# Hyena and HGRN mixer followed by a product-key expert feed-forward layer

A Trainium2 kernel in Tile, and a series of changes to it. Each change is traced through the code, then its result is given.

The mixer computes a long-convolution branch and a gated recurrent branch for 512 tokens, using matmuls whose F32 operands are split into a high and a low F32R part. The expert layer scores 128 subkeys per half, keeps 16 of each, and `select` picks the best 16 of 50 candidate pairs per head. For token blocks 1 to 3, `gates_out` builds dense gate planes through one-hot matmuls into the DRAM tile `Gd`. `act_row` computes the activations of 128 expert rows at a time, and `combine` accumulates the products in the PSUM tiles `acc`; token block 0 gathers its expert rows by indirect DMA. Helpers such as `weave`, which steps generators, fix the order in which the code issues work, and the scheduler derives slots and semaphores from the recorded reads and writes of each tile.

## The inputs

The reference program's inputs, by name, type and shape:

~~~text
x: float32 [1, 512, 1024]
norm_mix_g: float32 [1, 1024]
w_in: float32 [1, 1024, 10240]
hgrn_lb_logits: float32 [2, 1024]
hgrn_norm_g: float32 [1, 128]
hyena_conv_w: float32 [1, 3, 3072]
hyena_conv_b: float32 [1, 3072]
filt_w1: float32 [1, 33, 64]
filt_b1: float32 [1, 64]
filt_freq1: float32 [1, 64]
filt_w2: float32 [1, 64, 64]
filt_b2: float32 [1, 64]
filt_freq2: float32 [1, 64]
filt_w3: float32 [1, 64, 2048]
filt_decay: float32 [1, 2048]
hyena_bias: float32 [1, 1024]
w_branch_a: float32 [1, 1024, 1024]
w_branch_b: float32 [1, 1024, 1024]
w_out: float32 [1, 1024, 1024]
norm_ffn_g: float32 [1, 1024]
peer_w_q: float32 [1, 1024, 2048]
peer_subkeys: float32 [1, 8, 2, 128, 128]
peer_u: float32 [1, 16384, 1024]
peer_v: float32 [1, 16384, 1024]
norm_final_g: float32 [1024]
~~~

## The kernel

This version passes the check below. Parts that the changes do not touch are left out, as marked.

~~~python
import math
from contextlib import ExitStack
from itertools import islice
import numpy as np
import concourse.bass as bass
import concourse.tile as tile
from concourse import mybir
F32 = mybir.dt.float32
F32R = mybir.dt.float32r
I32 = mybir.dt.int32
U32 = mybir.dt.uint32
U8 = mybir.dt.uint8
BF16 = mybir.dt.bfloat16
AF = mybir.ActivationFunctionType
ALU = mybir.AluOpType
AX = mybir.AxisListType
PSUM = bass.MemoryType.PSUM
DRAM = bass.MemoryType.DRAM
P = 128
L = 512
D = 1024
KB = D // P
TB = L // P
HEADS = 8
NK = 128
TOPK = 16
EPS = 1e-6
LEVELS = (128, 64, 32, 16, 8, 4, 2)
PAIRS = [(a, b) for a in range(TOPK) for b in range(TOPK) if (a + 1) * (b + 1) <= TOPK]
NPAIR = len(PAIRS)
NEG = -3.0e38
VEC = {}
# ... lines 33 to 38 left out
NVEC = _o
_c2 = (np.array([2 * math.pi - 6.28125], np.float32).view(np.uint32) & np.uint32(0xFFFFF000)).view(np.float32)[0]
TWO_PI = (6.28125, float(_c2), float(2 * math.pi - 6.28125 - float(_c2)))
PI_IN = float(np.float32(3.1415925))
class Ctx:
    pass
def weave(main, fill, per):
    spent = 0.0
    for c in main:
        spent += c or 0.0
        while spent >= per:
            spent -= per
            next(fill, None)
    for _ in fill:
        pass
def mixed(main, fill, n):
    for i, c in enumerate(main):
        yield c
        if i % n == n - 1:
            next(fill, None)
    yield from fill
def run(gen):
    for _ in gen:
        pass
def split(nc, hi, lo, src, eng=None):
    nc.scalar.copy(hi, src)
    return (eng or nc.vector).tensor_sub(lo, src, hi).ins
def mm3(nc, out, terms, stop=True):
    n = len(terms)
    for i, ((ah, al), (bh, bl)) in enumerate(terms):
        nc.tensor.matmul(out, ah, bh, start=(i == 0), stop=False)
        nc.tensor.matmul(out, ah, bl, start=False, stop=False)
        nc.tensor.matmul(out, al, bh, start=False, stop=(stop and i == n - 1))
def vcol(C, name, i=0, n=1):
    o, w = VEC[name]
    return C.vec[:, o + i : o + i + n]
def log_table(C, after=None):
    if after is None:
        return C.nc.scalar.preload_act_table_set("natural_log_exp_and_others").ins
    with C.tc.issue_after(after):
        return C.nc.scalar.preload_act_table_set("natural_log_exp_and_others").ins
def rstd_from(C, out, ms, scale):
    C.nc.scalar.activation(out, ms, AF.Ln, scale=scale, bias=C.eps)
    C.nc.scalar.activation(out, out, AF.Exp, scale=-0.5)
def load_w(C, src, shape, tag="", eng=None):
    nc = C.nc
    raw = C.wraw.tile(shape, F32, name="wraw" + tag)
    nc.sync.dma_start(raw, src)
    hi = C.whi.tile(shape, F32R, name="whi" + tag)
    lo = C.whi.tile(shape, F32R, name="wlo" + tag)
    split(nc, hi, lo, raw, eng)
    return hi, lo
def proj(C, src, xh, xl, eng=None):
    hi, lo = load_w(C, src, [P, KB, P], eng=eng)
    ps = C.ps_mm.tile([P, L], F32, name="ps_mm")
    mm3(C.nc, ps, [((hi[:, k], lo[:, k]), (xh[:, k], xl[:, k])) for k in range(KB)])
    return ps
def block_kernel(tc, a, stop=None):
    nc = tc.nc
    with ExitStack() as ctx:
        const = ctx.enter_context(tc.tile_pool(name="const", bufs=1))
        ident = const.tile([P, P], F32, name="ident")
        ones = const.tile([P, P], F32, name="ones")
        nc.vector.memset(ones, 1.0)
        vec = const.tile([P, NVEC], F32, name="vec")
        nc.scalar.dma_start(vec, a["vec"])
        nc.scalar.dma_start(ident, a["ident"])
        epsc = const.tile([P, 1], F32, name="epsc")
        nc.vector.memset(epsc, EPS)
        C = Ctx()
        C.nc, C.tc, C.a, C.ident, C.ones, C.vec, C.eps, C.stop = nc, tc, a, ident, ones, vec, epsc, stop
        C.outer = ctx
        dp = ctx.enter_context(tc.tile_pool(name="dram", bufs=1, space=DRAM))
        C.Gd = dp.tile([12, P, P * 32], F32, name="Gd")
        C.hd = dp.tile([L, D], F32, name="hd")
        C.kept = dp.tile([KEPT, P, ND], F32, name="kept")
# ... lines 115 to 117 left out
def mixer(C):
    nc, tc, a = C.nc, C.tc, C.a
    wctx = C.wctx = ExitStack()
    C.wraw = wctx.enter_context(tc.tile_pool(name="wraw", bufs=3))
    C.whi = wctx.enter_context(tc.tile_pool(name="whi", bufs=2))
    C.ps_mm = wctx.enter_context(tc.tile_pool(name="ps_mm", bufs=3, space=PSUM))
    C.ps_x = wctx.enter_context(tc.tile_pool(name="ps_x", bufs=5, space=PSUM))
    xctx = ExitStack()
    xp = xctx.enter_context(tc.tile_pool(name="xp", bufs=1))
    xh = xp.tile([P, KB, L], F32R, name="xh")
    xl = xp.tile([P, KB, L], F32R, name="xl")
    with tc.tile_pool(name="norm", bufs=1) as np_, tc.tile_pool(name="norm2", bufs=3) as n2:
        xT = np_.tile([P, KB, L], F32, name="xT")
        ss = C.ps_x.tile([P, L], F32, name="ps_x")
        for k in range(KB):
            nc.sync.dma_start(xT[:, k], a["xT"][:, k])
            sq = n2.tile([P, L], F32, name="sq")
            nc.scalar.activation(sq, xT[:, k], AF.Square)
            nc.tensor.matmul(ss, C.ones, sq, start=(k == 0), stop=(k == KB - 1))
        rs = np_.tile([P, L], F32, name="rs")
        rstd_from(C, rs, ss, 1.0 / D)
        for k in range(KB):
            xn = n2.tile([P, L], F32, name="xn")
# ... lines 141 to 143 left out
    branch = rctx.enter_context(tc.tile_pool(name="branch", bufs=1, side="right"))
    C.yb = mg = branch.tile([P, KB, L], F32, name="yb")
# ... lines 146 to 149 left out
    with tc.tile_pool(name="gb", bufs=1) as cp, tc.tile_pool(name="gw", bufs=4) as w2:
        yh = cp.tile([P, KB, L], F32R, name="yh")
        yl = cp.tile([P, KB, L], F32R, name="yl")
# ... lines 153 to 155 left out
        for db in range(KB + 2):
            if db < KB:
                ps = proj(C, a["w_in"][72 + db], xh, xl)
                gt = w2.tile([P, L], F32, name="gt")
# ... lines 160 to 164 left out
    ap = rctx.enter_context(tc.tile_pool(name="branch_a", bufs=1, side="right"))
    ya = ap.tile([P, KB, L], F32, name="ya")
    ga = ap.tile([P, KB, L], F32, name="ga")
# ... lines 168 to 171 left out
    with tc.tile_pool(name="yah", bufs=1, side="right") as yp:
        yh = yp.tile([P, KB, L], F32R, name="yah")
        yl = yp.tile([P, KB, L], F32R, name="yal")
# ... lines 175 to 180 left out
        wo = C.wo = C.woctx.enter_context(tc.tile_pool(name="wo", bufs=1))
        mh = wo.tile([P, KB, L], F32R, name="mgh")
        ml = wo.tile([P, KB, L], F32R, name="mgl")
        C.wos = []
        w2 = C.woctx.enter_context(tc.tile_pool(name="gwa", bufs=2))
        for db in range(KB):
            ps = proj(C, a["w_a"][db], yh, yl)
            t = w2.tile([P, L], F32, name="gt")
# ... lines 189 to 195 left out
def load_wo(C, pool, c):
    nc = C.nc
    if c % 2 == 0:
        C.wos.append((pool.tile([P, KB, 2 * P], F32R, name=f"woh{c}"), pool.tile([P, KB, 2 * P], F32R, name=f"wol{c}")))
    hi, lo = C.wos[c // 2]
    o = (c % 2) * P
    raw = C.wraw.tile([P, KB, P], F32, name="wraw")
    nc.sync.dma_start(raw, C.a["w_o"][c])
    split(nc, hi[:, :, o : o + P], lo[:, :, o : o + P], raw, nc.gpsimd if c % 2 else None)
def reverse(ap):
    step, n = ap.ap[1]
    return bass.AP(ap.tensor, ap.offset + step * (n - 1), [ap.ap[0], [-step, n]])
def hyena(C, ctx, xh, xl):
    nc, tc, a = C.nc, C.tc, C.a
    cp = ctx.enter_context(tc.tile_pool(name="hyc", bufs=1))
    w2 = ctx.enter_context(tc.tile_pool(name="hyw", bufs=2))
    HC = 256
    FH = 64
    NJ = HC // P
    H = L // 2
    def conv(dst, blk):
        ps = proj(C, a["w_in"][40 + blk], xh, xl, nc.gpsimd if blk % 2 else None)
        nc.scalar.activation(dst, ps, AF.Identity, scale=vcol(C, "cw1", blk), bias=vcol(C, "cb", blk))
        nc.vector.scalar_tensor_tensor(dst[:, 1:], ps[:, : L - 1], vcol(C, "cw0", blk), dst[:, 1:], op0=ALU.mult, op1=ALU.add)
        nc.vector.scalar_tensor_tensor(dst[:, : L - 1], ps[:, 1:], vcol(C, "cw2", blk), dst[:, : L - 1], op0=ALU.mult, op1=ALU.add)
    dft = {}
    hid2 = cp.tile([FH, L], F32, name="hid2")
    alt = cp.tile([1, H + 2], F32R, name="alt")
    altc = cp.tile([P, 1], F32R, name="altc")
    def setup(once):
        for name, w in (("ce", H + 2), ("so", H), ("co", H), ("se", H), ("coT", H), ("soT", H + 2)):
            hi = cp.tile([P, 2, w], F32R, name=name + "h")
            lo = cp.tile([P, 2, w], F32R, name=name + "l")
            for t in range(2):
                raw = once.tile([P, L], F32, name="dftraw", tag="ow", bufs=3)[:, :w]
# ... lines 231 to 233 left out
        raw = once.tile([P, L], F32, name="dftraw", tag="ow", bufs=3)
# ... lines 235 to 238 left out
        zT = w2.tile([P, L], F32, name="zT", tag="x1")[:33]
        nc.scalar.dma_start(zT, a["zT"])
        fw1 = once.tile([33, FH], F32, name="fw1")
        nc.scalar.dma_start(fw1, a["f_w1"])
        fw2 = once.tile([FH, FH], F32, name="fw2")
        nc.scalar.dma_start(fw2, a["f_w2"])
        def sine_layer(dst, ps, b, q):
            arg = once.tile([P, L], F32, name="arg", tag="ow", bufs=3)[:FH]
            kf = once.tile([P, L], F32, name="kf", tag="ow", bufs=3)[:FH]
            nc.vector.tensor_scalar(arg, ps, vcol(C, b)[:FH], vcol(C, q)[:FH], op0=ALU.add, op1=ALU.mult)
            MAGIC = 1.5 * 2.0**23
            nc.vector.tensor_scalar(kf, arg, 1.0 / (2 * math.pi), MAGIC, op0=ALU.mult, op1=ALU.add)
            nc.vector.tensor_scalar(kf, kf, -MAGIC, None, op0=ALU.add)
            for c in TWO_PI:
                nc.vector.scalar_tensor_tensor(arg, kf, -c, arg, op0=ALU.mult, op1=ALU.add)
            nc.vector.tensor_scalar(arg, arg, PI_IN, -PI_IN, op0=ALU.min, op1=ALU.max)
            nc.scalar.activation(dst, arg, AF.Sin)
        hid1 = w2.tile([P, L], F32, name="hid1", tag="vv")[:FH]
        ps = C.ps_x.tile([P, L], F32, name="ps_x")
        nc.tensor.matmul(ps[:FH], fw1, zT, start=True, stop=True)
        sine_layer(hid1, ps[:FH], "f_b1", "f_q1")
        ps = C.ps_x.tile([P, L], F32, name="ps_x")
        nc.tensor.matmul(ps[:FH], fw2, hid1, start=True, stop=True)
        sine_layer(hid2, ps[:FH], "f_b2", "f_q2")
    def ft(dst, mat, fb, src, mid=None):
        mh, ml = dft[mat]
        sl = slice(fb * P, fb * P + P)
        mm3(nc, dst, [((mh[:, t, sl], ml[:, t, sl]), (src[0][:, t], src[1][:, t])) for t in range(2)], stop=mid is None)
        if mid is not None:
            nc.tensor.matmul(dst, alt[:, sl], mid[0], start=False, stop=False)
            nc.tensor.matmul(dst, alt[:, sl], mid[1], start=False, stop=True)
    def nyquist(dst, src, mid):
        for t in range(2):
            nc.tensor.matmul(dst, altc, src[0][:, t], start=(t == 0), stop=False)
            nc.tensor.matmul(dst, altc, src[1][:, t], start=False, stop=False)
        nc.tensor.matmul(dst, alt[:, 0:1], mid[0], start=False, stop=False)
        nc.tensor.matmul(dst, alt[:, 0:1], mid[1], start=False, stop=True)
    def psum(w=HC):
        return C.ps_x.tile([P, L], F32, name="ps_x")[:, :w]
    def hl(pool, shape, name, **kw):
        tag = kw.pop("tag", name)
        return (pool.tile(shape, F32R, name=name + "h", tag=tag + "h", **kw),
                pool.tile(shape, F32R, name=name + "l", tag=tag + "l", **kw))
    for half in range(D // HC):
        x0 = cp.tile([P, NJ, L], F32, name="x0")
        u = cp.tile([P, NJ, L], F32, name="u")
# ... lines 285 to 287 left out
        for j in range(NJ):
            cb = half * NJ + j
            x1 = w2.tile([P, L], F32, name="x1")
            vv = w2.tile([P, L], F32, name="vv")
# ... lines 292 to 295 left out
            sd = w2.tile([P, 2, H], F32, name="sd")
# ... lines 297 to 311 left out
        if half == 0:
            with tc.tile_pool(name="hyo", bufs=1, side="right") as once:
                setup(once)
        fw3 = w2.tile([FH, 2, HC], F32, name="fw3", bufs=1)
        nc.scalar.dma_start(fw3, a["f_w3"].rearrange("f (d c) -> f d c", d=2)[:, :, half * HC : half * HC + HC])
        decb = w2.tile([P, 2, HC], F32, name="decb", bufs=1)
# ... lines 318 to 321 left out
        pm_ = w2.tile([P, 2, 4, HC], F32, name="pm", bufs=1)
        for t in range(TB):
            win = w2.tile([P, 2, HC], F32, name="win")
# ... lines 325 to 340 left out
        for q in range(2):
            fh, fl = hl(cp, [P, 4, HC], f"f{q}")
            for o, op in ((0, ALU.add), (2, ALU.subtract)):
                t_ = w2.tile([P, 2, HC], F32, name="fold")
# ... lines 345 to 349 left out
        for fb in range(4):
# ... lines 351 to 353 left out
            k_ = cp.tile([P, HC], F32, name=f"kA{fb}")
# ... lines 355 to 361 left out
            k_ = cp.tile([P, HC], F32, name=f"kB{fb}")
            nc.scalar.mul(k_, ps, 2.0 / 1024)
            kB.append(k_)
        kN = w2.tile([1, HC], F32, name="kN", bufs=1)
# ... lines 366 to 370 left out
        for fb in range(4):
# ... lines 372 to 376 left out
            t1 = w2.tile([P, HC], F32, name="t1")
            t2 = w2.tile([P, HC], F32, name="t2")
# ... lines 379 to 382 left out
            t3 = w2.tile([P, HC], F32, name="t3", tag="t1")
            t4 = w2.tile([P, HC], F32, name="t4", tag="t2")
# ... lines 385 to 390 left out
        yn = w2.tile([1, HC], F32, name="yn", bufs=1)
        nc.vector.tensor_mul(yn, un[:1], kN)
        YN = hl(cp, [1, HC], "YN", tag="fm0")
        split(nc, YN[0], YN[1], yn)
        for j in range(NJ):
# ... lines 396 to 411 left out
            y = w2.tile([P, L], F32, name="yconv")
            ya_ = w2.tile([P, H], F32, name="yodd")
# ... lines 414 to 419 left out
def hgrn(C, ctx, xh, xl, ya, ga):
    nc, tc, a = C.nc, C.tc, C.a
    cp = ctx.enter_context(tc.tile_pool(name="hgc", bufs=1))
    lb = cp.tile([P, HEADS], F32, name="lb")
    omlb = cp.tile([P, HEADS], F32, name="omlb")
    lbs = cp.tile([P, HEADS], F32, name="lbs")
    mx = cp.tile([P, HEADS], F32, name="lbmx")
    e0 = cp.tile([P, 2, HEADS], F32, name="lbe")
# ... lines 428 to 436 left out
    masks = cp.tile([P, len(LEVELS), P], U8, name="masks")
    with tc.tile_pool(name="mskf", bufs=1) as mp:
        mf = mp.tile([P, len(LEVELS), P], F32, name="mf")
        nc.scalar.dma_start(mf, a["masks"])
        nc.vector.tensor_copy(masks, mf)
    smask = cp.tile([P, L], F32, name="smask")
    nc.scalar.dma_start(smask, a["smask"])
    w1 = ctx.enter_context(tc.tile_pool(name="hgw1", bufs=1))
    w2 = ctx.enter_context(tc.tile_pool(name="hgw", bufs=2))
    def ap(t, off, dims):
        base = t[:]
        return bass.AP(base.tensor, base.offset + off, [base.ap[0]] + dims)
    st = {}
    def project(hd):
        raw = w2.tile([P, 4, L], F32, name="raw")
        for j, blk in enumerate((8 + hd, 16 + hd, hd, 32 + hd)):
            ps = proj(C, a["w_in"][blk], xh, xl, nc.gpsimd if j % 2 else None)
            nc.scalar.copy(raw[:, j], ps)
            yield
        st[hd] = [raw]
    def values(hd):
        ps = proj(C, a["w_in"][24 + hd], xh, xl, nc.gpsimd)
        vT = w1.tile([P, L], F32, name="vT")
        nc.scalar.copy(vT, ps)
        st[hd].append(vT)
    def transposed(hd):
        vT = st[hd].pop()
        pt = C.ps_x.tile([P, L], F32, name="ps_x")
        for t in range(TB):
            nc.tensor.transpose(pt[:, t * P : t * P + P], vT[:, t * P : t * P + P], C.ident)
        vh = w2.tile([P, TB, P], F32, name="vh")
        nc.scalar.copy(vh, pt.rearrange("p (t c) -> p t c", t=TB))
        st[hd].insert(1, vh)
    def gates():
        for db in range(KB):
            ps = proj(C, a["w_in"][64 + db], xh, xl, nc.gpsimd if db % 2 else None)
            nc.scalar.copy(ga[:, db], ps)
            yield
    def sigmoids(hd):
        raw = st[hd][0]
        KQ = w2.tile([P, 3, L], F32, name="KQ")
        sg = w1.tile([P, 2, L], F32, name="sg")
        so = w2.tile([P, 2, L], F32, name="so")
        lf = w1.tile([P, 2, L + 1], F32, name="lf")
# ... lines 481 to 489 left out
    def scores(hd):
        raw, vh, KQ, so, lf = st[hd]
        Z = w1.tile([P, 2, L], F32, name="Z")
        nc.vector.tensor_tensor_scan(Z[:, 0], smask, lf[:, 0, 1:], 0.0, op0=ALU.mult, op1=ALU.add)
        nc.vector.tensor_tensor_scan(Z[:, 1], lf[:, 1, :L], smask, 0.0, op0=ALU.add, op1=ALU.mult)
        sct = w2.tile([P, 4, P], F32, name="sct")
        ksum = w1.tile([P, L], F32, name="ksum")
        nc.gpsimd.tensor_add(ksum, KQ[:, 0], KQ[:, 2])
        pd = C.ps_x.tile([P, L], F32, name="ps_x")
# ... lines 499 to 503 left out
        tot = w1.tile([P, 2, 4], F32, name="tot")
        nc.vector.tensor_copy(tot[:, 0], Z[:, 0, P - 1 :: P])
        nc.vector.tensor_add(tot[:, 1], Z[:, 1, P - 1 :: P], lf[:, 1, P::P])
        edec = w1.tile([P, 2, 4], F32, name="edec")
        nc.scalar.activation(edec, tot, AF.Exp)
        EZ = w1.tile([P, 2, L], F32, name="EZ")
        E0 = w1.tile([P, 2, L], F32, name="E0")
# ... lines 511 to 517 left out
        S = w1.tile([P, 2, 3, P], F32, name="S")
        for dr in range(2):
            src = EZ[:, 0] if dr == 0 else E0[:, 1]
            pt = C.ps_x.tile([P, L], F32, name="ps_x")
# ... lines 522 to 524 left out
            KT = w1.tile([P, 3, P], F32, name=f"KT{dr}")
            nc.scalar.copy(KT, pt[:, : 3 * P].rearrange("p (j k) -> p j k", j=3))
            pst = C.ps_x.tile([P, L], F32, name="ps_x")
# ... lines 528 to 542 left out
        for li, m in enumerate(LEVELS):
            hm, nb = m // 2, L // m
            Dt = w2.tile([P, 2, L], F32, name="Dt")
            KM = w2.tile([P, 2, L], F32, name="KM")
# ... lines 547 to 556 left out
            pl = C.ps_x.tile([P, L], F32, name="ps_x")
# ... lines 558 to 566 left out
    def outputs(hd):
        raw, vh, KQ, so, lf, sct, S, EZ, E0 = st[hd]
        po = C.ps_x.tile([P, L], F32, name="ps_x")
# ... lines 570 to 576 left out
        o2 = w1.tile([P, L], F32, name="o2")
        nc.scalar.activation(o2, po, AF.Square)
        st[hd] += [po, o2]
    def normed(hd):
        so, po, o2 = st[hd][3], st[hd][-2], st[hd][-1]
        pm = C.ps_x.tile([P, L], F32, name="ps_x")
        nc.tensor.matmul(pm, C.ones, o2, start=True, stop=True)
        rs = w1.tile([P, L], F32, name="hrs")
        rstd_from(C, rs, pm, 1.0 / P)
        nc.vector.tensor_mul(rs, po, rs)
        nc.vector.scalar_tensor_tensor(ya[:, hd], rs, vcol(C, "hg"), so[:, 1], op0=ALU.mult, op1=ALU.mult)
    gate = gates()
    run(project(0))
    sigmoids(0)
    values(0)
    transposed(0)
    for hd in range(HEADS):
        last = hd == HEADS - 1
        weave(scores(hd), islice(gate, KB - 2) if last else project(hd + 1), 4.6 if last else 6.0)
        if not last:
            with tc.issue_after(st[hd].pop()):
                sigmoids(hd + 1)
            values(hd + 1)
# ... lines 600 to 602 left out
        normed(hd)
    return gate
def token_rstd(C, pool, src, name):
    nc = C.nc
    junk = pool.tile([P, D], F32, name="junk", bufs=1)
    ms = pool.tile([P, 1], F32, name=name)
    nc.scalar.activation(junk, src, AF.Square, accum_out=ms)
    rstd_from(C, ms, ms, 1.0 / D)
    return ms
GTB = 0
DTB = (1, 2, 3)
ND = len(DTB) * P
T0 = DTB[0] * P
RING = 20
KEPT = 20
LEFT = 3
WHO = ("vva", "vvp")
LAG = 2
GQ = 32
NG = ND // GQ
WEIGHT = 2.2
END = 8
PER = 4.2
LAST = 3
GR = 8
def peer(C, ctx, mh, ml):
    nc, tc, a = C.nc, C.tc, C.a
    cp = ctx.enter_context(tc.tile_pool(name="prc", bufs=1, side="right"))
    xh = cp.tile([P, KB, L], F32R, name="pxh")
    xl = cp.tile([P, KB, L], F32R, name="pxl")
    xg = cp.tile([P, D], F32, name="xg")
    gate = cp.tile([P, TB, P], F32, name="gate")
    eid = cp.tile([P, TB, P], F32, name="eid")
    v16 = cp.tile([P, TB, 16, TOPK], F32, name="v16")
    i16 = cp.tile([P, TB, 16, TOPK], U32, name="i16")
    pio = cp.tile([P, NPAIR], F32, name="pio")
    nc.gpsimd.iota(pio, pattern=[[1, NPAIR]], base=0, channel_multiplier=0, allow_small_or_imprecise_dtypes=True)
    iota = cp.tile([P, P, 4], BF16, name="iota")
    nc.gpsimd.iota(iota, pattern=[[1, P], [0, 4]], base=0, channel_multiplier=0, allow_small_or_imprecise_dtypes=True)
    gidx = cp.tile([P, P], I32, name="gidx")
    gdot = cp.tile([P, P], F32, name="gdot")
    gw = cp.tile([P, P], F32, name="gw")
    queries(C, mh, ml, xh, xl, xg, v16, i16)
    C.wctx.close()
    if C.stop == "mixer":
        return
    rowctx = ExitStack()
    pu = rowctx.enter_context(tc.tile_pool(name="pu", bufs=2))
    ring = rowctx.enter_context(tc.tile_pool(name="ring", bufs=RING + 2))
    ps_a = ctx.enter_context(tc.tile_pool(name="ps_a", bufs=2, space=PSUM))
    acts = {}
    anchor = [None]
    last_gelu = [None]
    def act_row(r):
        raw = pu.tile([P, KB, P], F32, name="uraw", bufs=3)
        nc.sync.dma_start(raw, a["uT"][r])
        uh = pu.tile([P, KB, P], F32R, name="uh")
        ul = pu.tile([P, KB, P], F32R, name="ul")
        anchor[0] = split(nc, uh, ul, raw, nc.gpsimd)
        pa = ps_a.tile([P, 512], F32, name="ps_a")
        mm3(nc, pa[:, :ND], [((uh[:, k], ul[:, k]), (xh[:, k, T0 : T0 + ND], xl[:, k, T0 : T0 + ND])) for k in range(KB)])
        g = ring.tile([P, ND], F32, name="gact")
        last_gelu[0] = nc.scalar.activation(g, pa[:, :ND], AF.Gelu_apprx_tanh).ins
        if r in kept:
            nc.scalar.dma_start(C.kept[kept.index(r)], g)
        else:
            acts[r] = g
    kept = [r for r in range(NK) if (r + 1) * KEPT // NK > r * KEPT // NK]
    todo = [r for r in range(NK) if r not in kept]
    def act_rows():
        for r in kept:
            act_row(r)
            yield
        for _ in range(RING - LEFT):
            act_row(todo.pop(0))
            yield
    with tc.tile_pool(name="slw", bufs=2) as sw, tc.tile_pool(name="gb", bufs=1) as gb, \
            tc.tile_pool(name="go", bufs=3) as go, tc.tile_pool(name="ps_g", bufs=3, space=PSUM) as ps_g:
        def main():
            yield from select(C, sw, DTB[0], v16, i16, gate, eid, pio)
            for k, tb in enumerate(DTB):
                nxt = select(C, sw, DTB[k + 1], v16, i16, gate, eid, pio) if k + 1 < len(DTB) else iter(())
                yield from mixed(gates_out(C, gb, go, ps_g, k, tb, gate, eid, iota), nxt, 3)
        weave(main(), act_rows(), PER)
        if C.stop == "select":
            nc.sync.dma_start(a["dbg2"][:, 0], gate)
            nc.sync.dma_start(a["dbg2"][:, 1], eid)
    pv = rowctx.enter_context(tc.tile_pool(name="pv", bufs=2))
    gp = rowctx.enter_context(tc.tile_pool(name="gp", bufs=3))
    sw = rowctx.enter_context(tc.tile_pool(name="slw2", bufs=1))
    ps_o = ctx.enter_context(tc.tile_pool(name="ps_o", bufs=1, space=PSUM))
    acc = [ps_o.tile([P, 2, 512], F32, name=f"acc{t}") for t in range(len(DTB))]
    gacc = xg
    def gather(tab, j):
        t = gp.tile([P, D], F32, name="grow")
        with tc.issue_after(anchor[0]):
            nc.gpsimd.indirect_dma_start(out=t, out_offset=None, in_=tab,
                                         in_offset=bass.IndirectOffsetOnAxis(ap=gidx[:, j : j + 1], axis=0))
        return t
    def gathered():
        yield from select(C, sw, GTB, v16, i16, gate, eid, pio, 1)
        nc.vector.tensor_copy(gidx, eid[:, GTB])
        for j in range(P):
            t = gather(a["u"], j)
            nc.vector.scalar_tensor_tensor(t, t, 1.0, xg, op0=ALU.mult, op1=ALU.mult, accum_out=gdot[:, j : j + 1])
            yield 1.2
        nc.scalar.activation(gw, gdot, AF.Gelu_apprx_tanh)
        nc.vector.tensor_mul(gw, gw, gate[:, GTB])
        for j in range(P):
            t = gather(a["v"], j)
            if j == 0:
                nc.vector.tensor_scalar(gacc, t, gw[:, 0:1], None, op0=ALU.mult)
            else:
                nc.vector.scalar_tensor_tensor(gacc, t, gw[:, j : j + 1], gacc, op0=ALU.mult, op1=ALU.add)
            yield 1.2
    prep = {}
    def prepare(r):
        raw = pv.tile([P, D], F32, name="vraw")
        nc.sync.dma_start(raw, a["v"][r * P : r * P + P])
        vh = pv.tile([P, D], F32R, name="vh", bufs=LAST)
        vl = pv.tile([P, D], F32R, name="vl", bufs=LAST)
        split(nc, vh, vl, raw)
        if r % GR == 0:
            gt = pv.tile([P, NG, GR * GQ], F32, name="gt")
            nc.sync.dma_start(gt, C.Gd[:, :, r * GQ : (r + GR) * GQ].rearrange("g p x -> p g x"))
            prep["gt"] = gt
        o = (r % GR) * GQ
        if r in kept:
            g = pv.tile([P, ND], F32, name="gkept")
            nc.sync.dma_start(g, C.kept[kept.index(r)])
        else:
            g = acts.pop(r)
        g3 = g.rearrange("p (g t) -> p g t", t=GQ)
        nc.vector.tensor_mul(g3, g3, prep["gt"][:, :, o : o + GQ])
        gh = pv.tile([P, ND], F32R, name="gh", bufs=LAST)
        gl = pv.tile([P, ND], F32R, name="gl", bufs=LAST)
        split(nc, gh, gl, g)
        prep[r] = vh, vl, gh, gl
    def combine(r, ks=range(len(DTB))):
        vh, vl, gh, gl = prep[r]
        for k in ks:
            ts_ = slice(k * P, k * P + P)
            for c in range(2):
                ds_ = slice(c * 512, c * 512 + 512)
                nc.tensor.matmul(acc[k][:, c], gh[:, ts_], vh[:, ds_], start=(r == 0), stop=False)
                nc.tensor.matmul(acc[k][:, c], gh[:, ts_], vl[:, ds_], start=False, stop=False)
                nc.tensor.matmul(acc[k][:, c], gl[:, ts_], vh[:, ds_], start=False, stop=(r == NK - 1))
    def rows():
        act_row(todo.pop(0))
        prepare(0)
        for _ in range(LEFT - 1):
# ... lines 754 to 772 left out
    with tc.tile_pool(name="fin", bufs=1) as fp, tc.tile_pool(name="fin2", bufs=2) as f2:
        gf = fp.tile([P, D], F32, name="gf")
        nc.scalar.dma_start(gf, a["g_fin"].to_broadcast([P, D]))
        for tb in (GTB,) + DTB:
            ht = f2.tile([P, D], F32, name="ht")
# ... lines 778 to 782 left out
def queries(C, mh, ml, xh, xl, xg, v16, i16):
    nc, tc, a = C.nc, C.tc, C.a
    with tc.tile_pool(name="wo4", bufs=1) as w4, tc.tile_pool(name="wo2", bufs=2) as wo2:
        load_wo(C, w4, 6)
        load_wo(C, w4, 7)
        gfn = w4.tile([P, D], F32, name="gfn")
        nc.scalar.dma_start(gfn, a["g_ffn"].to_broadcast([P, D]))
        xns = []
        def turn(tb):
            for half in range(2):
                pt = C.ps_x.tile([P, 512], F32, name="ps_x")
                for j in range(4):
                    k = half * 4 + j
                    nc.tensor.transpose(pt[:, j * P : j * P + P], xns[tb][:, k * P : k * P + P], C.ident)
                ks = slice(half * 4, half * 4 + 4)
                ts_ = slice(tb * P, tb * P + P)
                split(nc, xh[:, ks, ts_], xl[:, ks, ts_], pt.rearrange("p (j t) -> p j t", j=4))
        for tb in range(TB):
            h = wo2.tile([P, D], F32, name="h")
            nc.scalar.dma_start(h, a["x"][tb * P : tb * P + P])
            ts_ = slice(tb * P, tb * P + P)
            for c, (hi, lo) in enumerate(C.wos):
                ps = C.ps_mm.tile([P, L], F32, name="ps_mm")
# ... lines 806 to 817 left out
        for hp in range(2):
            hi, lo = load_w(C, a["w_q"][hp], [P, KB, P])
            first.append((hi, lo, C.ps_mm.tile([P, L], F32, name="ps_mm")))
        for half in range(2):
            for hp in range(2):
                hi, lo, ps = first[hp]
                ts_ = slice(half * 256, half * 256 + 256)
                mm3(nc, ps[:, ts_], [((hi[:, k], lo[:, k]), (xh[:, k, ts_], xl[:, k, ts_])) for k in range(KB)])
            if half == 0:
                turn(TB - 1)
    C.woctx.close()
    with tc.tile_pool(name="slc", bufs=1) as cp, tc.tile_pool(name="slw0", bufs=2) as w2:
        sk = cp.tile([P, 16, P], F32, name="sk")
        nc.scalar.dma_start(sk, a["skT"])
        def scores(hp, ps):
            qT = w2.tile([P, L], F32, name="qT")
            nc.scalar.copy(qT, ps)
            pt = C.ps_x.tile([P, 512], F32, name="ps_x")
            for tb in range(TB):
                nc.tensor.matmul(pt[:, tb * P : tb * P + P], qT[:, tb * P : tb * P + P], sk[:, hp], start=True, stop=True)
            s = w2.tile([P, TB, P], F32, name="s")
            nc.scalar.copy(s, pt.rearrange("p (t n) -> p t n", t=TB))
            for tb in range(TB):
                top16(C, w2, v16[:, tb, hp], i16[:, tb, hp], s[:, tb])
        for hp in range(16):
            scores(hp, first[hp][2] if hp < 2 else proj(C, a["w_q"][hp], xh, xl, nc.gpsimd if hp % 2 else None))
def pair_groups():
    out, o, aa = [], 0, 0
    while aa < TOPK:
        nb = TOPK // (aa + 1)
        ae = aa
        while ae < TOPK and TOPK // (ae + 1) == nb:
            ae += 1
        out.append((aa, ae - aa, nb, o))
        o += (ae - aa) * nb
        aa = ae
    return out
def select(C, w2, tb, v16, i16, gate, eid, pio, ahead=2):
    nc = C.nc
    i16f = w2.tile([P, 16, TOPK], F32, name="i16f")
    nc.vector.tensor_copy(i16f, i16[:, tb])
    ctop = w2.tile([P, HEADS, TOPK], F32, name="ctop")
    cpos = w2.tile([P, HEADS, TOPK], U32, name="cpos")
    cs = w2.tile([P, HEADS, NPAIR], F32, name="cs")
    ci = w2.tile([P, HEADS, NPAIR], F32, name="ci")
    i1x = w2.tile([P, HEADS, TOPK], F32, name="i1x")
    vv = v16[:, tb].rearrange("p (h q) k -> p h q k", q=2)
    ii = i16f.rearrange("p (h q) k -> p h q k", q=2)
    nc.vector.tensor_scalar(i1x, ii[:, :, 0], 128.0, None, op0=ALU.mult)
    for a0, na, nb, off in pair_groups():
        for dst, x1, x2 in ((cs, vv[:, :, 0], vv[:, :, 1]), (ci, i1x, ii[:, :, 1])):
            nc.vector.tensor_tensor(
                dst[:, :, off : off + na * nb].rearrange("p h (a b) -> p h a b", b=nb),
                x1[:, :, a0 : a0 + na, None].to_broadcast([P, HEADS, na, nb]),
                x2[:, :, None, :nb].to_broadcast([P, HEADS, na, nb]), op=ALU.add)
    yield 2.5
    for hd in range(HEADS):
        top16(C, w2, ctop[:, hd], cpos[:, hd], cs[:, hd])
    yield 5.0
    ex = w2.tile([P, HEADS, TOPK], F32, name="ex")
    sm = w2.tile([P, HEADS], F32, name="sm")
    mx = w2.tile([P, HEADS], F32, name="mx")
    nc.vector.tensor_reduce(mx, ctop, axis=AX.X, op=ALU.max)
    nc.vector.tensor_tensor(ex, ctop, mx[:, :, None].to_broadcast([P, HEADS, TOPK]), op=ALU.subtract)
    nc.scalar.activation(ex, ex, AF.Exp)
    nc.vector.reduce_sum(sm, ex, axis=AX.X)
    nc.vector.reciprocal(sm, sm)
    nc.vector.tensor_tensor(gate[:, tb].rearrange("p (h k) -> p h k", h=HEADS), ex,
                            sm[:, :, None].to_broadcast([P, HEADS, TOPK]), op=ALU.mult)
    cpf = w2.tile([P, HEADS, TOPK], F32, name="cpf")
    nc.vector.tensor_copy(cpf, cpos)
    yield 1.5
    shape = [P, TOPK, NPAIR]
    found = []
    def reduce():
        hd, one = found.pop(0)
        nc.vector.reduce_sum(eid[:, tb, hd * TOPK : hd * TOPK + TOPK], one, axis=AX.X)
    for hd in range(HEADS):
        one = w2.tile(shape, F32, name="one", bufs=ahead + 1)
        nc.vector.tensor_tensor(one, pio[:, None, :].to_broadcast(shape), cpf[:, hd, :, None].to_broadcast(shape),
                                op=ALU.is_equal)
        nc.gpsimd.tensor_mul(one, one, ci[:, hd, None, :].to_broadcast(shape))
        found.append((hd, one))
        if hd >= ahead:
            reduce()
        yield 1.8
    while found:
        reduce()
def gates_out(C, gb, go, ps_g, k, tb, gate, eid, iota):
    nc = C.nc
    i1 = gb.tile([P, P], F32, name="i1")
    i2 = gb.tile([P, P], F32, name="i2")
    ii = gb.tile([P, P], I32, name="ii")
    nc.vector.tensor_copy(ii, eid[:, tb])
    nc.vector.tensor_scalar(ii, ii, 127, None, op0=ALU.bitwise_and)
    nc.vector.tensor_copy(i2, ii)
    nc.vector.tensor_sub(i1, eid[:, tb], i2)
    nc.vector.tensor_scalar(i1, i1, 1.0 / 128, None, op0=ALU.mult)
    tr = gb.tile([P, P // 4, 2, 4], BF16, name="tr")
    tg = gb.tile([P, 3, P], F32, name="tg")
    tp = gb.tile([P, P // 4, 3, 4], BF16, name="tp")
    pt = ps_g.tile([P, 512], F32, name="ps_g")
    for j, src in enumerate((i1, i2, gate[:, tb])):
        nc.tensor.transpose(pt[:, j * P : j * P + P], src, C.ident)
    nc.scalar.copy(tr.rearrange("p b j t -> p j b t"), pt[:, : 2 * P].rearrange("p (j b t) -> p j b t", j=2, t=4))
    left = pt[:, 2 * P : 3 * P]
    for j in range(3):
        nc.scalar.copy(tp[:, :, j], left.rearrange("p (b t) -> p b t", t=4))
        if j < 2:
            nc.vector.tensor_sub(tg[:, 2 * j].rearrange("p (b t) -> p b t", t=4), left.rearrange("p (b t) -> p b t", t=4), tp[:, :, j])
            left = tg[:, 2 * j]
    nc.scalar.copy(tg[:, 1].rearrange("p (b t) -> p b t", t=4), tp[:, :, 1])
    NB = P // 4
    made, prods = {}, {}
    for b in range(NB + LAG + 1):
        if b < NB:
            one = go.tile([P, 2, P, 4], BF16, name="one", bufs=4)
            o2 = go.tile([P, 3, P, 4], BF16, name="o2", bufs=4)
            nc.vector.tensor_tensor(one, iota[:, None].to_broadcast([P, 2, P, 4]),
                                    tr[:, b, :, None, :].to_broadcast([P, 2, P, 4]), op=ALU.is_equal)
            who = WHO[b % len(WHO)]
            n = who.count("v")
            nc.vector.tensor_tensor(o2[:, :n], one[:, 1:2].to_broadcast([P, n, P, 4]),
                                    tp[:, b, :n, None, :].to_broadcast([P, n, P, 4]), op=ALU.mult)
            for j in range(n, 3):
                if who[j] == "p":
                    nc.gpsimd.tensor_mul(o2[:, j], one[:, 1], tp[:, b, j, None, :].to_broadcast([P, P, 4]))
                else:
                    for q in range(4):
                        nc.scalar.activation(o2[:, j, :, q], one[:, 1, :, q], AF.Copy, scale=tg[:, j, b * 4 + q : b * 4 + q + 1])
            made[b] = one, o2
        if LAG <= b < NB + LAG:
            one, o2 = made.pop(b - LAG)
            pg = prods[b - LAG] = ps_g.tile([P, 512], F32, name="ps_g")
            for q in range(4):
                for j in range(3):
                    nc.tensor.matmul(pg[:, q * P : q * P + P], o2[:, j, :, q], one[:, 0, :, q], start=(j == 0), stop=(j == 2))
        if b > LAG:
            g, t0 = divmod((b - LAG - 1) * 4, GQ)
            if t0 == 0:
                Gs = gb.tile([P, P, GQ], F32, name="Gs", bufs=2)
            nc.scalar.copy(Gs[:, :, t0 : t0 + 4].rearrange("p i t -> p t i"), prods.pop(b - LAG - 1).rearrange("p (t i) -> p t i", t=4))
            if t0 + 4 == GQ:
                nc.sync.dma_start(C.Gd[k * (P // GQ) + g], Gs.rearrange("p i t -> p (i t)"))
        yield 0.4
def top16(C, pool, val, idx, src):
    nc = C.nc
    rest = pool.tile(list(src.shape), F32, name="rest", tag=f"rest{src.shape[-1]}")
    nc.vector.max(val[:, 0:8], src)
    nc.vector.max_index(idx[:, 0:8], val[:, 0:8], src)
    nc.vector.match_replace(rest, val[:, 0:8], src, NEG)
    nc.vector.max(val[:, 8:16], rest)
    nc.vector.max_index(idx[:, 8:16], val[:, 8:16], rest)
def constants():
    H = L // 2
    n = np.arange(H)
    def trig(f, k, t):
        return f(2 * np.pi * ((k[None, :] * t[:, None]) % (2 * L)) / (2 * L))
    blk = lambda m: np.ascontiguousarray(m.reshape(2, P, -1).transpose(1, 0, 2), np.float32)
    sign = ((-1.0) ** n)[:, None]
    zero = np.zeros((H, 1))
    c = {"ce": blk(np.concatenate([trig(np.cos, 2 * n, n), sign, zero], 1)), "se": blk(trig(np.sin, 2 * n, n)),
         "co": blk(trig(np.cos, 2 * n + 1, n)), "so": blk(trig(np.sin, 2 * n + 1, n)),
         "coT": blk(trig(np.cos, 2 * n + 1, n).T),
         "soT": blk(np.concatenate([trig(np.sin, 2 * n + 1, n).T, sign, zero], 1)),
         "alt": np.concatenate([sign[:, 0], [1.0, 0.0]])[None].astype(np.float32),
         "altc": sign[:P].astype(np.float32), "ident": np.eye(P, dtype=np.float32)}
    s = np.arange(P)[:, None]
    t = np.arange(P)[None, :]
    masks = np.stack([((s // m) == (t // m)) & ((s % m < m // 2) != (t % m < m // 2)) for m in LEVELS], 1)
    c["masks"] = masks.astype(np.float32)
    sm = np.ones((P, L), np.float32)
    sm[:, ::P] = 0
    c["smask"] = sm
    pos = np.arange(L, dtype=np.float32)
    tt = (pos / np.float32(L - 1)).astype(np.float32)
    bands = np.linspace(1e-4, 15, 16, dtype=np.float32)
    an = (np.float32(2.0 * math.pi / L) * pos[:, None]) * bands[None, :]
    z = np.concatenate([tt[:, None], np.cos(an), -np.sin(an)], -1).astype(np.float32)
    order = np.concatenate([np.arange(H + 1), np.arange(L - 1, H, -1)])
    c["zT"] = np.ascontiguousarray(z[order].T)
    c["_negt"] = np.ascontiguousarray(-tt[order].reshape(TB, P).T)
    ks = np.full((P, 1), 2.0 / 1024, np.float32)
    ks[0] = 1.0 / 1024
    c["_kscale"] = ks
    return c
def layout(inputs):
    A = {k: np.asarray(v) for k, v in inputs.items()}
# ... lines 1006 to 1018 left out
    out["w_q"] = cols(A["peer_w_q"][0], P)
    out["skT"] = ca(A["peer_subkeys"][0].reshape(16, NK, P).transpose(2, 0, 1))
    out["uT"] = ca(A["peer_u"][0].reshape(NK, NK, KB, P).transpose(0, 3, 2, 1))
    out["u"] = ca(A["peer_u"][0])
    out["v"] = ca(A["peer_v"][0])
# ... lines 1024 to 1030 left out
    def put(name, v):
        o, wd = VEC[name]
        v = v.reshape(-1)
        if v.shape[0] == 64:
            vec[:64, o] = v
        else:
            vec[:, o : o + wd] = v.reshape(wd, P).T
# ... lines 1038 to 1055 left out
def kernel(**inputs):
    import concourse.bacc as bacc
    from concourse.bass_utils import run_bass_kernel_spmd
    arrays = layout(inputs)
    nc = bacc.Bacc("TRN2", target_bir_lowering=False, num_devices=1)
    args = {k: nc.dram_tensor("in_" + k, v.shape, mybir.dt.from_np(v.dtype), kind="ExternalInput").ap()
            for k, v in arrays.items()}
    args["out"] = nc.dram_tensor("out", (L, D), F32, kind="ExternalOutput").ap()
    with tile.TileContext(nc) as tc:
        block_kernel(tc, args)
    r = run_bass_kernel_spmd(nc, [{"in_" + k: v for k, v in arrays.items()}], core_ids=[0])
    return np.asarray(r.results[0]["out"]).reshape(1, L, D)
~~~

## The check

Each version is built for the chip and then run in the instruction-level simulator with its race detector on. The run must end, and the outputs must be finite and agree with the reference within bounds. A version can fail by a data race (a PSUM bank conflict among them), a semaphore race, a deadlock, NaN or inf, wrong values, a read of memory that it has not written, or a refusal by the build. The simulator fills memory that was never written with NaN and refuses most reads of bytes that still belong to an earlier tile. Tile gives a tile its slot at its first write; tiles of one tag take their slots in the order in which the code first writes them, while other ready work may be reordered; a deadlock over slots is found when the kernel is built.

## Change 1, to the kernel above

~~~diff
--- before.py
+++ after.py
@@ -677,7 +677,7 @@
             act_row(todo.pop(0))
             yield
     with tc.tile_pool(name="slw", bufs=2) as sw, tc.tile_pool(name="gb", bufs=1) as gb, \
-            tc.tile_pool(name="go", bufs=3) as go, tc.tile_pool(name="ps_g", bufs=3, space=PSUM) as ps_g:
+            tc.tile_pool(name="go", bufs=3) as go, tc.tile_pool(name="ps_g", bufs=5, space=PSUM) as ps_g:
         def main():
             yield from select(C, sw, DTB[0], v16, i16, gate, eid, pio)
             for k, tb in enumerate(DTB):
~~~

The change raises `bufs` of the PSUM pool `ps_g` from 3 to 5, so that `gates_out` can have more product tiles in flight. Two things are to be checked: whether all PSUM pools open at the same time as `ps_g` fit together in the eight banks, and whether the `acc` tiles of `ps_o` are first written only after the last reads of the `ps_g` tiles whose banks they take.

`C.wctx.close()` closes `ps_mm` and `ps_x` before `ps_a` is opened. `ps_a` holds two `[P, 512]` F32 tiles of 2 KiB per partition, so two banks. In `ps_g` the tiles `pt` and `pg` carry the same name and share one tag, so five slots are five banks. Two and five make seven of the eight banks that the Trainium skill's PSUM page counts. A product is written at step `b` and copied out at the next step by `prods.pop(b - LAG - 1)`, so three slots already hold `pt` and two products; the other two only add lead.

`ps_o` is opened after the `with` that holds `ps_g`. Its three `[P, 2, 512]` F32 tiles take two banks each, six in all, and eight with `ps_a`. `weave(main(), act_rows(), PER)` runs both generators to their end inside that `with`, so every copy into `Gs` is recorded before a matmul of `combine`. A tile's release depends on all its readers, and the first write of an `acc` tile waits for the releases of the tiles whose banks it takes. Each product is read before its bank is overwritten.

Verdict: it passes the check.

Result: the version passed the check.

## Change 2, to the kernel above

~~~diff
--- before.py
+++ after.py
@@ -613,8 +613,8 @@
 DTB = (1, 2, 3)
 ND = len(DTB) * P
 T0 = DTB[0] * P
-RING = 20
-KEPT = 20
+RING = 18
+KEPT = 24
 LEFT = 3
 WHO = ("vva", "vvp")
 LAG = 2
@@ -622,7 +622,7 @@
 NG = ND // GQ
 WEIGHT = 2.2
 END = 8
-PER = 4.2
+PER = 3.0
 LAST = 3
 GR = 8
 def peer(C, ctx, mh, ml):
@@ -635,8 +635,11 @@
     eid = cp.tile([P, TB, P], F32, name="eid")
     v16 = cp.tile([P, TB, 16, TOPK], F32, name="v16")
     i16 = cp.tile([P, TB, 16, TOPK], U32, name="i16")
-    pio = cp.tile([P, NPAIR], F32, name="pio")
-    nc.gpsimd.iota(pio, pattern=[[1, NPAIR]], base=0, channel_multiplier=0, allow_small_or_imprecise_dtypes=True)
+    pio = cp.tile([P, NPAIR, TOPK // 2], BF16, name="pio")
+    with tc.tile_pool(name="pid", bufs=1) as ip:
+        pid = ip.tile([P, NPAIR], F32, name="pid")
+        nc.scalar.dma_start(pid, a["pair"].to_broadcast([P, NPAIR]))
+        nc.vector.tensor_copy(pio, pid[:, :, None].to_broadcast([P, NPAIR, TOPK // 2]))
     iota = cp.tile([P, P, 4], BF16, name="iota")
     nc.gpsimd.iota(iota, pattern=[[1, P], [0, 4]], base=0, channel_multiplier=0, allow_small_or_imprecise_dtypes=True)
     gidx = cp.tile([P, P], I32, name="gidx")
@@ -841,17 +844,20 @@
                 top16(C, w2, v16[:, tb, hp], i16[:, tb, hp], s[:, tb])
         for hp in range(16):
             scores(hp, first[hp][2] if hp < 2 else proj(C, a["w_q"][hp], xh, xl, nc.gpsimd if hp % 2 else None))
-def pair_groups():
-    out, o, aa = [], 0, 0
-    while aa < TOPK:
-        nb = TOPK // (aa + 1)
-        ae = aa
-        while ae < TOPK and TOPK // (ae + 1) == nb:
-            ae += 1
-        out.append((aa, ae - aa, nb, o))
-        o += (ae - aa) * nb
-        aa = ae
-    return out
+def pair_groups(lo, hi, o=0):
+    out = []
+    for aa in range(TOPK):
+        b0, nb = lo // (aa + 1), hi // (aa + 1) - lo // (aa + 1)
+        if out and out[-1][2:4] == [b0, nb]:
+            out[-1][1] += 1
+        elif nb:
+            out.append([aa, 1, b0, nb, o])
+        o += nb
+    return out, o
+FIRST, NFIRST = pair_groups(0, TOPK // 2)
+OTHERS, _ = pair_groups(TOPK // 2, TOPK, NFIRST)
+PAIR_ID = [PAIRS.index((x, y)) for g in (FIRST, OTHERS) for a0, na, b0, nb, _ in g
+           for x in range(a0, a0 + na) for y in range(b0, b0 + nb)]
 def select(C, w2, tb, v16, i16, gate, eid, pio, ahead=2):
     nc = C.nc
     i16f = w2.tile([P, 16, TOPK], F32, name="i16f")
@@ -864,12 +870,12 @@
     vv = v16[:, tb].rearrange("p (h q) k -> p h q k", q=2)
     ii = i16f.rearrange("p (h q) k -> p h q k", q=2)
     nc.vector.tensor_scalar(i1x, ii[:, :, 0], 128.0, None, op0=ALU.mult)
-    for a0, na, nb, off in pair_groups():
-        for dst, x1, x2 in ((cs, vv[:, :, 0], vv[:, :, 1]), (ci, i1x, ii[:, :, 1])):
+    for dst, x1, x2, groups in ((cs, vv[:, :, 0], vv[:, :, 1], pair_groups(0, TOPK)[0]), (ci, i1x, ii[:, :, 1], FIRST + OTHERS)):
+        for a0, na, b0, nb, off in groups:
             nc.vector.tensor_tensor(
                 dst[:, :, off : off + na * nb].rearrange("p h (a b) -> p h a b", b=nb),
                 x1[:, :, a0 : a0 + na, None].to_broadcast([P, HEADS, na, nb]),
-                x2[:, :, None, :nb].to_broadcast([P, HEADS, na, nb]), op=ALU.add)
+                x2[:, :, None, b0 : b0 + nb].to_broadcast([P, HEADS, na, nb]), op=ALU.add)
     yield 2.5
     for hd in range(HEADS):
         top16(C, w2, ctop[:, hd], cpos[:, hd], cs[:, hd])
@@ -884,23 +890,27 @@
     nc.vector.reciprocal(sm, sm)
     nc.vector.tensor_tensor(gate[:, tb].rearrange("p (h k) -> p h k", h=HEADS), ex,
                             sm[:, :, None].to_broadcast([P, HEADS, TOPK]), op=ALU.mult)
-    cpf = w2.tile([P, HEADS, TOPK], F32, name="cpf")
+    cpf = w2.tile([P, HEADS, TOPK], BF16, name="cpf")
     nc.vector.tensor_copy(cpf, cpos)
     yield 1.5
-    shape = [P, TOPK, NPAIR]
     found = []
     def reduce():
-        hd, one = found.pop(0)
-        nc.vector.reduce_sum(eid[:, tb, hd * TOPK : hd * TOPK + TOPK], one, axis=AX.X)
-    for hd in range(HEADS):
-        one = w2.tile(shape, F32, name="one", bufs=ahead + 1)
-        nc.vector.tensor_tensor(one, pio[:, None, :].to_broadcast(shape), cpf[:, hd, :, None].to_broadcast(shape),
-                                op=ALU.is_equal)
-        nc.gpsimd.tensor_mul(one, one, ci[:, hd, None, :].to_broadcast(shape))
-        found.append((hd, one))
-        if hd >= ahead:
-            reduce()
-        yield 1.8
+        out, ex = found.pop(0)
+        nc.vector.reduce_sum(out, ex, axis=AX.X)
+    H2, K2 = 2, TOPK // 2
+    for hd in range(0, HEADS, H2):
+        for k0, n in ((0, NFIRST), (K2, NPAIR)):
+            one = w2.tile([P, H2, NPAIR, K2], BF16, name="one", bufs=2)
+            ex = w2.tile([P, H2, K2, NPAIR], F32, name="exp", bufs=ahead + 1)
+            nc.vector.tensor_tensor(one[:, :, :n], pio[:, None, :n].to_broadcast([P, H2, n, K2]),
+                                    cpf[:, hd : hd + H2, None, k0 : k0 + K2].to_broadcast([P, H2, n, K2]), op=ALU.is_equal)
+            nc.gpsimd.tensor_mul(ex[:, :, :, :n], one[:, :, :n].rearrange("p h j k -> p h k j"),
+                                 ci[:, hd : hd + H2, None, :n].to_broadcast([P, H2, K2, n]))
+            out = eid[:, tb].rearrange("p (h k) -> p h k", k=TOPK)[:, hd : hd + H2, k0 : k0 + K2]
+            found.append((out, ex[:, :, :, :n]))
+            if len(found) > ahead:
+                reduce()
+            yield 0.7 if k0 == 0 else 1.3
     while found:
         reduce()
 def gates_out(C, gb, go, ps_g, k, tb, gate, eid, iota):
@@ -931,8 +941,8 @@
     made, prods = {}, {}
     for b in range(NB + LAG + 1):
         if b < NB:
-            one = go.tile([P, 2, P, 4], BF16, name="one", bufs=4)
-            o2 = go.tile([P, 3, P, 4], BF16, name="o2", bufs=4)
+            one = go.tile([P, 2, P, 4], BF16, name="one", bufs=LAG + 2)
+            o2 = go.tile([P, 3, P, 4], BF16, name="o2", bufs=LAG + 2)
             nc.vector.tensor_tensor(one, iota[:, None].to_broadcast([P, 2, P, 4]),
                                     tr[:, b, :, None, :].to_broadcast([P, 2, P, 4]), op=ALU.is_equal)
             who = WHO[b % len(WHO)]
@@ -996,6 +1006,7 @@
     z = np.concatenate([tt[:, None], np.cos(an), -np.sin(an)], -1).astype(np.float32)
     order = np.concatenate([np.arange(H + 1), np.arange(L - 1, H, -1)])
     c["zT"] = np.ascontiguousarray(z[order].T)
+    c["pair"] = np.array([PAIR_ID], np.float32)
     c["_negt"] = np.ascontiguousarray(-tt[order].reshape(TB, P).T)
     ks = np.full((P, 1), 2.0 / 1024, np.float32)
     ks[0] = 1.0 / 1024
~~~

The change resizes `RING`, `KEPT` and `PER`, and rewrites the id lookup in `select` with a reordered pair list, BF16 comparisons and a shorter list for ranks 0 to 7. Two things are to be checked: whether `pio` and `ci` share one pair order whose first `NFIRST` columns hold every pair of those ranks, and whether each `exp` slot is reduced before its next tile is written.

`FIRST` is `pair_groups(0, 8)`: 8 + 4 + 2 × 2 + 4 × 1 columns, so `NFIRST` is 20, exactly the pairs with (a+1)(b+1) ≤ 8. `OTHERS` starts at offset 20 with the remaining 30. `ci` is filled from `FIRST + OTHERS`, and `PAIR_ID` walks the same groups. `cs` keeps the order of `PAIRS`, so `cpos` holds the indices that `pio` lists. Pair (a, b) has at least (a+1)(b+1) − 1 other pairs with sums at least as large, so without ties ranks 0 to 7 lie in the first 20 columns. Indices up to 49 are exact in BF16.

Each `select` makes eight `exp` tiles. Before one is written, `found` holds at most `ahead` entries, so with `ahead + 1` slots the slot's previous tile already has its `reduce_sum`. That reduction reads only the `:n` columns just written.

`slw2` becomes 16,416 bytes per partition. With `prc` 52,512, `pu` 28,672, `ring` 30,720, `pv` 69,632 and `gp` 12,288 that is 210,240, inside the 208 KiB that the Trainium skill's SBUF page calls usable, leaving 2,752 for `const`. `act_rows` leaves `RING - LEFT` = 15 rows in the 20 slots of `ring`, and the slot of a kept row is freed by its store.

Verdict: it passes the check.

Result: the version passed the check.

## Change 3, on top of change 2

~~~diff
--- before.py
+++ after.py
@@ -680,7 +680,7 @@
             act_row(todo.pop(0))
             yield
     with tc.tile_pool(name="slw", bufs=2) as sw, tc.tile_pool(name="gb", bufs=1) as gb, \
-            tc.tile_pool(name="go", bufs=3) as go, tc.tile_pool(name="ps_g", bufs=3, space=PSUM) as ps_g:
+            tc.tile_pool(name="go", bufs=3) as go, tc.tile_pool(name="ps_g", bufs=5, space=PSUM) as ps_g:
         def main():
             yield from select(C, sw, DTB[0], v16, i16, gate, eid, pio)
             for k, tb in enumerate(DTB):
~~~

The change gives the PSUM pool `ps_g` five buffers in place of three, with the rewritten `select` left as it is. Two things are to be checked: whether `ps_g` and `ps_a` together stay within the eight PSUM banks while both are open, and whether `ps_o`, opened after `ps_g` closes, has room for its three `acc` tiles beside `ps_a`.

Every `ps_g` tile is `[P, 512]` F32, which is 2 KiB per partition or one bank, and `pt` and `pg` share the one tag `ps_g`. Five buffers therefore take five banks. `ps_a` with `bufs=2` and one `[P, 512]` tag takes two. `C.wctx.close()` has already closed `ps_mm` and `ps_x`, and `select` allocates only from the SBUF pool that it is handed. Seven of eight banks are in use. Three slots would cover what `gates_out` holds, namely `pt` and the products of two successive steps, so no writer of `ps_g` waits for a release that lies behind it in the code.

The `with` that owns `ps_g` ends after `weave` has run both generators to their end, and its five banks return. Only `ps_a` stays open through `ctx`. The tiles `acc0` to `acc2` are `[P, 2, 512]` F32, 4 KiB or two banks each, so `ps_o` takes six and the sum is eight. The first matmul into `acc[k][:, c]` waits for the releases of the tiles that held those banks, and each release follows the last read of its tile, which for a product is the copy into `Gs`.

Verdict: it passes the check.

Result: the version passed the check.

## Change 4, to the kernel above

~~~diff
--- before.py
+++ after.py
@@ -689,7 +689,6 @@
             nc.sync.dma_start(a["dbg2"][:, 1], eid)
     pv = rowctx.enter_context(tc.tile_pool(name="pv", bufs=2))
     gp = rowctx.enter_context(tc.tile_pool(name="gp", bufs=3))
-    sw = rowctx.enter_context(tc.tile_pool(name="slw2", bufs=1))
     ps_o = ctx.enter_context(tc.tile_pool(name="ps_o", bufs=1, space=PSUM))
     acc = [ps_o.tile([P, 2, 512], F32, name=f"acc{t}") for t in range(len(DTB))]
     gacc = xg
@@ -700,7 +699,6 @@
                                          in_offset=bass.IndirectOffsetOnAxis(ap=gidx[:, j : j + 1], axis=0))
         return t
     def gathered():
-        yield from select(C, sw, GTB, v16, i16, gate, eid, pio, 1)
         nc.vector.tensor_copy(gidx, eid[:, GTB])
         for j in range(P):
             t = gather(a["u"], j)
@@ -719,9 +717,12 @@
     def prepare(r):
         raw = pv.tile([P, D], F32, name="vraw")
         nc.sync.dma_start(raw, a["v"][r * P : r * P + P])
-        vh = pv.tile([P, D], F32R, name="vh", bufs=LAST)
-        vl = pv.tile([P, D], F32R, name="vl", bufs=LAST)
-        split(nc, vh, vl, raw)
+        vh = pv.tile([P, D], F32R, name="vh")
+        vl = pv.tile([P, D], F32R, name="vl")
+        late = r + RING >= NK
+        ins = split(nc, vh, vl, raw, nc.gpsimd if late else None)
+        if late:
+            anchor[0] = ins
         if r % GR == 0:
             gt = pv.tile([P, NG, GR * GQ], F32, name="gt")
             nc.sync.dma_start(gt, C.Gd[:, :, r * GQ : (r + GR) * GQ].rearrange("g p x -> p g x"))
~~~

The change removes the `select` call from `gathered` and its pool `slw2`, gives `vh` and `vl` two buffers, and moves the late splits in `prepare` to GpSimd as the new `anchor[0]`. Two things are to be checked: whether `eid[:, GTB]` and `gate[:, GTB]` are written before `gathered` reads them, and whether two slots suffice for all `vh` and `vl` tiles that `combine` still needs.

`eid` and `gate` are tiles of the pool `prc`, and `select` writes only its own block: `gate[:, tb]` by a multiply and `eid[:, tb, ...]` by the `reduce_sum` in `reduce`. `main` calls `select` with `DTB[0]` and `DTB[k + 1]`, so `tb` is 1, 2 and 3. The call with `GTB`, which is 0, stood in `gathered` and is removed. `gathered` now begins with `nc.vector.tensor_copy(gidx, eid[:, GTB])`, which reads 128 columns that `select` has not filled. `prc` is placed with `side="right"`, where the mixer's `yb` also lay, so those bytes still belong to an earlier tile. `gate[:, GTB]` has the same fault, but its read follows all 128 gathers of `u`, so `eid` is met first.

`vh` and `vl` fall back to the two buffers of `pv`; how many rows wait for `combine` depends on `rows`, most of which is left out. If the build finds no deadlock over them, slots decide when a tile can be written; they cannot supply the missing ids.

The read of `eid[:, GTB]` is refused. On a chip, stale words would become the row indices of the indirect DMA.

Verdict: it reads memory that it has not written, or goes out of bounds.

Result: the version read memory that it had not written, or went out of bounds.

~~~text
RuntimeError: Attempt to read data for sbuf tensor eid_6759 (id: 943) accessed memory that's potentially conflicting with
  - yb_168 (line 145, 
~~~

## Change 5, on top of change 3

~~~diff
--- before.py
+++ after.py
@@ -622,7 +622,7 @@
 NG = ND // GQ
 WEIGHT = 2.2
 END = 8
-PER = 3.0
+PER = 4.2
 LAST = 3
 GR = 8
 def peer(C, ctx, mh, ml):
~~~

The change raises `PER` from 3.0 to 4.2, so `weave` advances `act_rows` less often for the same work yielded by `main`. Two things are to be checked: whether `act_rows` still issues all its rows before `rows` relies on `acts` and `C.kept`, and whether the new interleaving leaves a release order in which every tile of `ring`, `pu` and `ps_a` gets its slot.

The first `select` yields 2.5 + 5.0 + 1.5 + 4 × (0.7 + 1.3) = 17.0, and each of three `gates_out` yields 35 × 0.4 = 14.0. `mixed` swallows the eleven yields of a following `select`, so `main` yields 59.0 and a `PER` of 4.2 advances `act_rows` 14 times. `act_rows` has 24 kept rows and `RING - LEFT` = 15 others, 39 in all. `weave` closes with `for _ in fill:`, which issues the other 25 inside the same `with` block, ahead of `rows`. All 24 planes of `C.kept` are then stored and 15 rows stand in `acts`. The load in `prepare` depends on the store to the same DRAM tile.

`main` touches no tile of `ring`, `pu` or `ps_a`. Each `act_row` reads its own `uraw` in `split`, its `uh` and `ul` in `mm3`, and its `pa` in the Gelu, so those slots are released by lines of that row. A kept `gact` is released by its DMA, and 15 others occupy 20 slots of `ring`. Every slot is freed by earlier code, at whichever step of `main` a row falls.

Verdict: it passes the check.

Result: the version passed the check.
